# A change to a kernel

A Trainium2 kernel in Tile for eight cores. Each change is traced through the code before it is run; then its result is given, and at the end why.

## The inputs

From the reference program:

~~~python
D_MODEL = 1024
BATCH = 1
SEQ = 512
DEPTH = 1
RWKV_WIDTH = 512
HEAD_DIM = 64
N_HEADS = RWKV_WIDTH // HEAD_DIM
CONV_WIDTH = D_MODEL - RWKV_WIDTH
CONV_KERNEL = 31
CONV_PAD = CONV_KERNEL // 2
DECAY_LORA = 64
ICLR_LORA = 64
GATE_LORA = 160
N_DIR = 2
D_FF = 2816
LN_EPS = 1e-5
GN_EPS = 64e-5
NORM_EPS = 1e-12
DEEPNORM_ALPHA = (2.0 * DEPTH) ** 0.25
DEEPNORM_BETA = (8.0 * DEPTH) ** -0.25
SHIFT_COLS = 3 * RWKV_WIDTH + N_DIR * DECAY_LORA + N_DIR * ICLR_LORA + GATE_LORA
IN_COLS = SHIFT_COLS + 2 * CONV_WIDTH
RWKV_SPLITS = (RWKV_WIDTH, 2 * RWKV_WIDTH, 3 * RWKV_WIDTH,
               3 * RWKV_WIDTH + N_DIR * DECAY_LORA,
               3 * RWKV_WIDTH + N_DIR * DECAY_LORA + N_DIR * ICLR_LORA)
kernel_name = "hybrid_rwkv7_conformer_conv_deepnorm_encoder"
~~~

The reference program's inputs, by name, type and shape, before any split over the cores:

~~~text
x: bfloat16 [1, 512, 1024]
ffn1_w_in: bfloat16 [1, 1024, 5632]
ffn1_w_out: bfloat16 [1, 2816, 1024]
w_in: bfloat16 [1, 1024, 2976]
mu_prev: bfloat16 [1, 1952]
mu_next: bfloat16 [1, 1952]
w0: bfloat16 [1, 2, 512]
w2: bfloat16 [1, 2, 64, 512]
a0: bfloat16 [1, 2, 512]
a2: bfloat16 [1, 2, 64, 512]
g2: bfloat16 [1, 160, 512]
k_k: bfloat16 [1, 512]
k_a: bfloat16 [1, 512]
r_k: bfloat16 [1, 8, 64]
lnx_g: bfloat16 [1, 512]
lnx_b: bfloat16 [1, 512]
conv_dw: bfloat16 [1, 31, 512]
conv_b: bfloat16 [1, 512]
conv_ln_g: bfloat16 [1, 512]
conv_ln_b: bfloat16 [1, 512]
w_out: bfloat16 [1, 1024, 1024]
ffn2_w_in: bfloat16 [1, 1024, 5632]
ffn2_w_out: bfloat16 [1, 2816, 1024]
ln1_g: bfloat16 [1, 1024]
ln1_b: bfloat16 [1, 1024]
ln2_g: bfloat16 [1, 1024]
ln2_b: bfloat16 [1, 1024]
ln3_g: bfloat16 [1, 1024]
ln3_b: bfloat16 [1, 1024]
~~~

## The kernel

This version passes the check below. Parts that the changes do not touch are left out, as marked.

~~~python
import math
import concourse.bass as bass
from concourse import mybir, masks
F32 = mybir.dt.float32
BF = mybir.dt.bfloat16
I32 = mybir.dt.int32
ACT = mybir.ActivationFunctionType
OP = mybir.AluOpType
GROUP = [list(range(8))]
CORES = ("core_a", "core_b", "hbm")
ALPHA = 2.0 ** 0.25
S = math.exp(-0.5)
HID = (128, 128, 96)
def input_shard_spec():
    return {
# ... lines 16 to 19 left out
        "w2": (None, None, None, CORES),
# ... lines 21 to 23 left out
        "k_a": (None, CORES),
        "r_k": (None, CORES, None),
        "lnx_g": (None, CORES),
        "lnx_b": (None, CORES),
# ... lines 28 to 47 stand in the diff
        if self.wps is None:
            self.wps = self.psum.tile([128, 512], F32, name="warm", tag="warm", bufs=1)
# ... lines 50 to 60 stand in the diff
        self.ident = self.sb([128, 128], BF, "ident")
        masks.make_identity(nc, self.ident[:])
        self.it = self.sb([128, 2, 64], I32, "iota")
        g.iota(self.it[:, 0, :], pattern=[[1, 64]], base=0, channel_multiplier=0)
# ... lines 65 to 69 left out
        self.E = self.sb([128, 2, 64], BF, "E")
        v.tensor_tensor(
            self.E[:], self.ident[:, 0:64].unsqueeze(1).broadcast_to([128, 2, 64]),
            self.ident[:, 64:128].unsqueeze(1).broadcast_to([128, 2, 64]), OP.add)
        self.cen = self.sb([128, 64], BF, "cen")
        v.tensor_scalar(self.cen[:], self.E[:, 0, :], -1.0 / 64.0, None, OP.add)
        self.nE = self.sb([128, 64], BF, "nE")
        v.tensor_scalar(self.nE[:], self.E[:, 0, :], -1.0, None, OP.mult)
        self.bd1, self.bd64, self.bd512 = (self.sb([128, 128], BF, n) for n in ("bd1", "bd64", "bd512"))
# ... lines 79 to 82 left out
        self.onerow = self.sb([1, 128], BF, "onerow")
        v.memset(self.onerow[:], 1.0)
    def wkv_consts(self):
        v = self.nc.vector
        t, p = self.it[:, 0, :], self.it[:, 1, :]
        x = self.sb([128, 2, 64], I32, "xor")
        v.tensor_scalar(p, p, 63, None, OP.bitwise_and)
        v.tensor_tensor(x[:, 0, :], t, p, OP.bitwise_xor)
        v.tensor_tensor(x[:, 1, :], t, p, OP.subtract)
        tri = {}
        for nm, op in (("up_s", OP.is_gt), ("up_i", OP.is_ge), ("lo_s", OP.is_lt), ("lo_i", OP.is_le)):
            tri[nm] = self.sb([128, 64], BF, nm)
            v.tensor_scalar(tri[nm][:], x[:, 1, :], 0, None, op)
        self.tri = ((tri["up_i"], tri["up_s"], tri["lo_s"]), (tri["lo_i"], tri["lo_s"], tri["up_s"]))
        self.mpos, self.mneg = self.sb([128, 2, 64], BF, "mpos"), self.sb([128, 2, 64], BF, "mneg")
        self.mrev = self.sb([128, 64], BF, "mrev")
        for sl, a, i, b in ((slice(0, 64), "up_s", "up_i", "lo_s"), (slice(64, 128), "lo_s", "lo_i", "up_s")):
            v.tensor_copy(self.mpos[sl, 0, :], tri[a][sl])
            v.tensor_copy(self.mpos[sl, 1, :], tri[i][sl])
            v.tensor_scalar(self.mrev[sl], tri[b][sl], -1.0, None, OP.mult)
        v.tensor_scalar(self.mneg[:], self.mpos[:], -1.0, None, OP.mult)
        self.lvl = []
        for l in range(6):
            off = self.sb([128, 64], BF, "off%d" % l)
            xs = self.sb([128, 64], I32, "xsh", tag="xsh", bufs=2)
            v.tensor_scalar(xs[:], x[:, 0, :], l, None, OP.arith_shift_right)
            v.tensor_scalar(off[:], xs[:], 1, None, OP.is_equal)
            self.lvl.append(off)
        self.m2 = self.sb([128, 64], BF, "m2")
        v.tensor_tensor(self.m2[:], self.lvl[0][:], self.mrev[:], OP.mult)
    def load_ffn(self, which, split):
        nc, pid = self.nc, self.pid
        wi = self.ins["ffn%d_w_in" % which]
        wo = self.ins["ffn%d_w_out" % which]
        w = self.sb([128, 8, 2, 352], BF, "wup", tag="wup")
        d = self.sb([128, 3, 1024], BF, "wdn", tag="wdn")
        kk = 8 // split
        for q in range(split):
            yield
            for g in range(2):
                nc.sync.dma_start(
                    out=w[:, q * kk:(q + 1) * kk, g, :],
                    in_=wi[0, q * kk * 128:(q + 1) * kk * 128, bass.ds(pid * 352 + 2816 * g, 352)].rearrange("(k p) f -> p k f", p=128))
        yield
        nc.sync.dma_start(out=d[:, 0:2, :], in_=wo[0, 0:256, :].rearrange("(k p) f -> p k f", p=128))
        nc.sync.dma_start(out=d[0:96, 2, :], in_=wo[0, 256:352, :])
        yield w, d
    def load_params(self):
        nc, ins, pid = self.nc, self.ins, self.pid
        P = self.sb([128, 128], BF, "P")
# ... lines 133 to 147 left out
        for nm, src in (("mpl", "mu_prev"), ("mnl", "mu_next")):
# ... lines 149 to 162 left out
        self.w0row = self.sb([1, 128], BF, "w0row")
        nc.gpsimd.dma_start(out=self.w0row[:], in_=ins["w0"][0].rearrange("d c -> (d c)").unsqueeze(0))
        self.P = P
    def load_params_dyn(self):
        r = self.row["mp_r"]
        for i, nm in enumerate(("mu_prev", "mu_next")):
            src = self.ins[nm][0, bass.ds(self.pid * 64, 1088)].rearrange("(j c) -> j c", c=64)[0:17:8]
            self.nc.sync.dma_start(out=self.P[r + 3 * i:r + 3 * i + 3, :].rearrange("p (a b) -> p a b", a=2),
                                   in_=src.unsqueeze(1).broadcast_to([3, 2, 64]))
    def params_transpose(self):
        self.lab = "prm"
        nc = self.nc
        pt = self.ps([128, 1024], BF)
        nc.tensor.transpose(pt[:, 0:128], self.P[:], self.ident[:])
        self.prm = self.sb([128, 128], F32, "prm")
        nc.vector.tensor_copy(self.prm[:], pt[:, 0:128])
    def col(self, name, i=0, sl=slice(0, 128)):
        r = self.row[name] + i
# ... lines 181 to 187 stand in the diff
        v.tensor_tensor(c[:], pair[:, :, 0], pair[:, :, 1], OP.add)
        v.tensor_scalar(c[:], c[:], -1.0, 1.0, OP.mult, OP.add)
        v.tensor_copy(c[64:128, :], pair[64:128, :, 0])
        self.sh1 = self.sb([128, 3, 128], BF, "sh1")
        self.sh2 = self.sb([64, 3, 128], BF, "sh2")
        ef = self.E[:].rearrange("p a b -> p (a b)")
# ... lines 194 to 196 left out
        cl = self.sb([128, 4], F32, "cl")
        a, b = self.row["mpl"], self.row["mnl"]
        v.tensor_tensor(cl[:], self.prm[:, a:a + 4], self.prm[:, b:b + 4], OP.add)
        v.tensor_scalar(cl[:], cl[:], -1.0, 1.0, OP.mult, OP.add)
        lcol = lambda w, j: (cl[:, j:j + 1], self.prm[:, a + j:a + j + 1], self.prm[:, b + j:b + j + 1])[w]
        self.dl = {}
        for j in (0, 2):
            t = self.sb([128, 3, 128], BF, "dl")
# ... lines 205 to 210 left out
        self.dl[3] = t
        self.a2s = self.sb([128, 3, 128], BF, "a2s")
        for w in range(3):
            v.tensor_scalar(self.a2s[:, w, :], self.a2bd[:], lcol(w, 1), None, OP.mult)
# ... lines 215 to 217 left out
        self.dwd = self.sb([128, 16, 64], BF, "dwd")
        self.hdw = hdw = self.sb([128, 16], F32, "hdw")
        r = self.row["dw"]
        v.tensor_scalar(hdw[:], self.prm[:, r:r + 16], 0.5, None, OP.mult)
        self.nkk = self.sb([128, 1], F32, "nkkc")
        v.tensor_scalar(self.nkk[:], self.col("k_k"), -1.0, None, OP.mult)
        self.hka = self.sb([128, 2], F32, "hka")
        v.tensor_scalar(self.hka[:, 0:1], self.col("k_a"), 0.5, None, OP.mult)
        v.tensor_scalar(self.hka[:, 1:2], self.col("k_a"), -0.5, 1.0, OP.mult, OP.add)
        self.ha0 = self.sb([128, 1], F32, "ha0")
        v.tensor_scalar(self.ha0[:], self.col("a0"), 0.5, None, OP.mult)
# ... lines 229 to 236 stand in the diff
        self.wl = self.sb([128, 8, 416], BF, "wl")
        nc.sync.dma_start(out=self.wl[:], in_=wi[0, :, 1536:1952].rearrange("(k p) f -> p k f", p=128))
        self.wm = self.sb([128, 8, 5, 2, 64], BF, "wm")
        for j, base in enumerate((0, 512, 1024, 1952, 2464)):
# ... lines 241 to 244 left out
        self.w2bd = self.sb([128, 128], BF, "w2bd")
        self.a2bd = self.sb([128, 128], BF, "a2bd")
        nc.vector.memset(self.w2bd[:], 0.0)
        nc.vector.memset(self.a2bd[:], 0.0)
        for d in range(2):
            sl = slice(64 * d, 64 * d + 64)
# ... lines 251 to 256 left out
    def after(self, dma, anchor):
        self.tc.add_manual_dep(dma.ins, anchor.ins.name,
                               mybir.DependencyInfo(mybir.DependencyClass.Sync, mybir.DependencyReason.DATA), reason="pace")
    def load_wout(self, anchor):
        self.wo = self.sb([128, 16, 1024], BF, "wo")
        src = self.ins["w_out"][0].rearrange("(r c) f -> c r f", c=64)
        for t in (1, 0):
            for h in range(2):
                for q in range(2):
                    r0 = t * 8 + q * 4
                    d = self.nc.sync.dma_start(out=self.wo[64 * h:64 * h + 64, r0:r0 + 4, :], in_=src[:, r0:r0 + 4, :])
                    self.after(d, anchor)
    def up_tile_bank(self):
        self.lab = "up"
        return self.ps([128, 2, 256], F32, tag="up", bufs=3)
# ... lines 272 to 281 left out
        self.lab = "dn"
# ... lines 283 to 291 left out
    def bcast(self, pairs):
        tc = self.tc
        with tc.collective(replica_groups=GROUP, shared_outs=[d for d, _, _ in pairs], sems=len(pairs)) as cc:
            incs = [cc.remote_dma_broadcast_einops(d, s, remote_sem=sem, **kw) for (d, s, kw), sem in zip(pairs, cc.sems)]
            for (d, _, _), sem, inc in zip(pairs, cc.sems, incs):
# ... lines 297 to 300 left out
        self.lab = "sum"
# ... lines 302 to 311 left out
    def stats(self, zz, n):
        self.lab = "st"
        st = self.ps([128, 2, n])
# ... lines 315 to 326 left out
    def newton(self, var, n, parts=128, floor=1e-12):
        v = self.nc.vector
        if parts == 128:
            v.tensor_scalar(var[:], var[:], floor, None, OP.max)
        y = self.sb([parts, n], F32, "rs")
        t = self.sb([parts, n], F32, "rt")
        v.tensor_scalar(y[:].bitcast(I32), var[:].bitcast(I32), -0.5, 0x5F3759DF, OP.mult, OP.add)
        for _ in range(2):
            v.tensor_tensor(t[:], y[:], y[:], OP.mult)
            v.scalar_tensor_tensor(t[:], var[:], -0.5, t[:], OP.mult, OP.mult)
            v.scalar_tensor_tensor(y[:], t[:], 1.5, y[:], OP.add, OP.mult)
        return y
    def gain_tiles(self, ln, half=False):
        g = self.nc.gpsimd
        out = []
        for nm in ("_g", "_b"):
            t = self.sb([128, 8, 32], BF, ln + nm)
            r = self.row[ln + nm]
            src = self.prm[:, r:r + 8].unsqueeze(2).broadcast_to([128, 8, 32])
            if half:
                g.tensor_scalar(t[:], src, 0.5, None, OP.mult)
            else:
                g.tensor_copy(t[:], src)
            out.append(t)
        return out
    def norm(self, zz, st, n, gains, out):
        v = self.nc.vector
        rs = self.rstd(st, n, 1e-5)
        zc = self.sb([128, 8, n], BF, "zc", tag="zc%d" % n, bufs=1 + (n == 32))
        v.tensor_tensor(zc[:], zz[:, :, 0, :], st[:, 0, :].unsqueeze(1).broadcast_to([128, 8, n]), OP.subtract)
        G, B = gains
# ... lines 358 to 362 left out
    def run(self):
        tc = self.tc
        E = mybir.EngineType
        with tc.manual_schedule(engines={E.PE, E.Activation, E.DVE, E.SP}):
            self.body()
    def body(self):
        nc, ins, tc = self.nc, self.ins, self.tc
# ... lines 370 to 379 left out
        ld = self.load_ffn(1, 4)
# ... lines 381 to 386 left out
        w1, d1 = next(ld)
# ... lines 388 to 410 left out
        h0, h1 = (self.sb([128, 3, 256], BF, "hT", tag="hT", bufs=2) for _ in range(2))
        for j in range(3):
            self.swiglu(banks[j], h0, j)
        def up1(j, xk, w, h):
            b = self.up_tile_bank()
            for k in range(8):
                self.up_mm(b, w, j, k, xk(k))
            self.swiglu(b, h, j)
        x1k = lambda k: xT[1][:, k, :]
        up1(0, x1k, w1, h1)
        send = [self.sb([128, 8, 8, 32], BF, "send", tag="send", bufs=2) for _ in range(2)]
        recv = [self.sb([128, 8, 256], BF, "recv", tag="recv", bufs=2) for _ in range(2)]
# ... lines 423 to 435 stand in the diff
        for m in range(8):
            nc.tensor.transpose(tp[:, 64 * m:64 * m + 64], xo_tok[:, 128 * m:128 * m + 128], self.ident[0:64, 0:64])
        nc.scalar.copy(x_own[:].rearrange("p m h f -> p (m h f)"), tp[:, 0:512])
        self.x1 = [self.sb([128, 8, 32], BF, "x1") for _ in range(2)]
        self.x1a = [self.sb([128, 8, 8, 32], BF, "x1a", tag="xa", bufs=2) for _ in range(2)]
        lraw = [self.sb([128, 4, 32], BF, "lraw") for _ in range(2)]
        lall = [self.sb([128, 8, 4, 32], BF, "lall", tag="lall", bufs=2) for _ in range(2)]
        rep = dict(repeat="R p f -> S p R f")
# ... lines 444 to 448 left out
        def ln1_tail(h, zz):
            st = self.stats(zz, 32)
            self.norm(zz, st, 32, self.gains[1], [self.x1[h][:]])
        def ln1_lora(h):
            lp = self.ps([128, 4, 32])
            for j, n in enumerate((128, 128, 128, 32)):
# ... lines 455 to 458 left out
            return [(fl3(self.x1a[h]), fl2(self.x1[h]), rep), (fl3(lall[h]), fl2(lraw[h]), rep)]
        nc.gpsimd.memset(lraw[0][:, 3, :], 0.0)
        nc.gpsimd.memset(lraw[1][:, 3, :], 0.0)
        self.mixer_buffers()
        self.chunk_tiles()
        zz = ln1_head(0)
        self.down(h1, d1, send[1], range(2), "aa")
# ... lines 466 to 536 stand in the diff
        self.warm(3)
        st = []
        for h in range(2):
            st.append(self.stats(zz[h], 32))
            self.warm(1)
        for h in range(2):
            self.norm(zz[h], st[h], 32, self.gains[2], [x2[h][:]])
        nc.scalar.preload_act_table(ACT.Silu)
        self.bcast([(fl3(x2a[h]), fl2(x2[h]), rep) for h in range(2)])
        self.warm(15)
        send = [self.sb([128, 8, 8, 32], BF, "send", tag="send", bufs=2) for _ in range(2)]
        recv = [self.sb([128, 8, 256], BF, "recv", tag="recv", bufs=2) for _ in range(2)]
        hh = [self.sb([128, 3, 256], BF, "hT", tag="hT", bufs=2) for _ in range(2)]
# ... lines 550 to 560 left out
        def ln3_norm(h, zz):
            st = self.stats(zz, 32)
# ... lines 563 to 573 left out
        def store(h):
            o = self.outs[0][0]
            for a in range(4):
                eng = (nc.sync, nc.scalar)[a % 2]
# ... lines 578 to 595 left out
    th = None
    def mixer_buffers(self):
        g = self.nc.gpsimd
        self.raw = [self.sb([128, 516], BF, "raw") for _ in range(3)]
# ... lines 600 to 605 left out
        self.lora = self.sb([128, 4, 516], BF, "lora")
        g.memset(self.lora[:, :, 0:1], 0.0)
        g.memset(self.lora[:, :, 513:516], 0.0)
    def project(self, h, js):
        self.lab = "pj"
        nc = self.nc
        if 4 in js:
            self.th = self.sb([128, 256], BF, "th")
        th = self.th
        for j in js:
            p = self.ps([128, 256])
            for k in range(8):
                self.anchor = self.mm(p[:], self.wm[:, k, j, :, :].rearrange("p a c -> p (a c)"), self.x1a[h][:, :, k, :],
# ... lines 619 to 633 stand in the diff
        p = self.ps([128, 512])
        self.mm(p[:], self.sh1[:, j, :], self.raw[j][:, 1:513], start=True, stop=False)
        self.mm(p[:], self.sh2[:, j, :], self.raw[j][0:64, 2:514], start=False, stop=True)
        return p
    def lshift(self, j, n, mats):
        p = self.ps([128, 512])
        for w, off in enumerate((1, 0, 2)):
            self.mm(p[0:n], mats[0:n, w, :], self.lora[0:n, j, off:off + 512], start=(w == 0), stop=(w == 2))
        return p
    def chunk_tiles(self):
        sb = self.sb
        self.GR = ((0, 192), (192, 512))
        self.SUB = ((0, 1, 2), (3, 4, 5), (6, 7))
        self.vt = [sb([128, len(ns), 64], BF, "vt") for ns in self.SUB]
        self.XS = [sb([128, 64], BF, "XS") for _ in range(8)]
        g = self.nc.gpsimd
        g.memset(self.XS[0][0:64], 0.0)
        g.memset(self.XS[7][64:128], 0.0)
        self.rkd = sb([128, 512], BF, "rkd")
        self.vb = [sb([128, b - a], BF, "vb") for a, b in self.GR]
# ... lines 654 to 759 stand in the diff
            p = self.ps([128, 512])
            for i, off in enumerate((1, 0, 2)):
                self.mm(p[0:n], self.dl[j][0:n, i, :], self.lora[0:n, j, off:off + 512], start=(i == 0), stop=(i == 2))
            s.activation(gd[0:n, half, :], p[0:n], ACT.Tanh, scale=0.5)
            v.tensor_scalar(gd[0:n, half, :], gd[0:n, half, :], 1.0, None, OP.add)
        yield
        gp = self.ps([128, 256])
        for h in range(2):
            self.mm(gp[D[h]], self.g2h[:, 0, :], gd[:, 0, 256 * h:256 * h + 256], start=True, stop=False)
            self.mm(gp[D[h]], self.g2h[0:32, 1, :], gd[0:32, 1, 256 * h:256 * h + 256], start=False, stop=True)
        s.copy(self.gate[:], gp[:])
        yield
# ... lines 772 to 778 stand in the diff
            self.mm(bp[D[h]], self.rkb[:], self.rkd[:, 256 * h:256 * h + 256])
        v.tensor_tensor(self.bon[:], bp[:], self.vfull[:], OP.mult)
        v.tensor_scalar(self.bon[:], self.bon[:], self.col("lnx_b"), None, OP.add)
        v.tensor_tensor(self.bon[:], self.bon[:], self.gate[:], OP.mult)
        v.tensor_scalar(self.gate[:], self.gate[:], self.col("lnx_g"), None, OP.mult)
# ... lines 784 to 792 stand in the diff
                    self.mm(cp[D[h]], self.dwd[:, j, :], self.u[:, 256 * h + 2 * j:256 * h + 2 * j + 256], start=(j == 0), stop=(j == 15))
            yield
# ... lines 795 to 804 stand in the diff
        N = len(ns)
        ar = gr["ar"]
        o = ns[0] - gr["c0"] // 64
        ch = lambda t, d, i: t[D[d], 64 * (o + i):64 * (o + i) + 64]
        E0 = self.E[:, 0, :]
        bN = lambda t: t.unsqueeze(1).broadcast_to([128, N, 64])
        bufs = dict(M=2, MT=2, T=2, lt=5)
        def t64(name):
            if name in bufs:
                return sb([128, N, 64], BF, name, tag="%s_%d" % (name, si), bufs=bufs[name])[:]
            return sb([128, N, 64], BF, name)[:]
        pairs = [(i, d) for i in range(N) for d in range(2)]
        ab, ak = sb([128, N, 2, 64], BF, "ab"), sb([128, N, 2, 64], BF, "ak")
        f2 = lambda ap: ap.rearrange("p a t -> p (a t)")
        for dst, src, msk in ((ab, gr["be"], self.mneg), (ak, gr["kap"], self.mpos)):
# ... lines 820 to 824 left out
            if dst is ab:
# ... lines 826 to 828 left out
                M, MT = t64("M"), t64("MT")
# ... lines 830 to 839 left out
        bt, kt, vt = t64("bt"), t64("kt"), self.vt[si]
# ... lines 841 to 857 left out
        for l in range(1, 6):
# ... lines 859 to 865 left out
            if l < 5:
# ... lines 867 to 871 left out
                M = M2
# ... lines 873 to 878 left out
            MT = MT2
            yield
        for _ in sd:
            pass
        MX = sb([128, N, 2, 64], BF, "MX")
# ... lines 884 to 889 left out
        for d, off in ((0, 63), (1, 0)):
# ... lines 891 to 896 left out
        GT, H, R = t64("GT"), t64("H"), t64("R")
        v.tensor_tensor(GT, p[:], dW, OP.add)
        p = self.ps([128, N, 64])
        for i, d in pairs:
            self.mm(p[D[d], i, :], bt[D[d], i, :], MX[D[d], i, 1, :], start=True, stop=False)
            self.mm(p[D[d], i, :], kt[D[d], i, :], vt[D[d], i, :], start=False, stop=True)
        s.copy(H, p[:])
        p = self.ps([128, N, 64])
        for i, d in pairs:
            self.mm(p[D[d], i, :], MX[D[d], i, 0, :], ab[D[d], i, 1, :])
        v.tensor_tensor(R, p[:], ar[:, o:o + N, 1, :], OP.add)
        for i, n in enumerate(ns):
            self.ab[n], self.ak[n], self.MX[n] = ab[:, i, 1, :], ak[:, i, 1, :], MX[:, i, 1, :]
            self.GT[n], self.H[n], self.R[n] = GT[:, i, :], H[:, i, :], R[:, i, :]
        yield
# ... lines 912 to 946 stand in the diff
        yf = Y[:].rearrange("p n t -> p (n t)")
        s.activation(y2[:], yf, ACT.Square)
        v.tensor_tensor(yg[:], yf, self.gate[:], OP.mult)
        self.warm(1)
        st = self.ps([128, 256])
        self.mm(st[:], self.bd64[:], y2[:])
        var = sb([128, 256], F32, "gv")
        s.activation(var[:], st[:], ACT.Ln, bias=self.gneps[:])
        s.activation(var[:], var[:], ACT.Exp, scale=-0.5)
        v.tensor_tensor(yg[:], yg[:], var[:], OP.mult)
# ... lines 957 to 975 stand in the diff
        mean, var = sb([128, 32], F32, "cmean"), sb([128, 32], F32, "cvar")
        v.tensor_copy(mean[:], st[:, 0, :])
        v.tensor_tensor(var[:], mean[:], mean[:], OP.mult)
        yield
        v.tensor_tensor(var[:], st[:, 1, :], var[:], OP.subtract)
        v.tensor_scalar(var[:], var[:], 0.0, 1e-5, OP.max, OP.add)
        yield
        y, t = sb([128, 32], F32, "crs"), sb([128, 32], F32, "crt")
        v.tensor_scalar(y[:].bitcast(I32), var[:].bitcast(I32), -0.5, 0x5F3759DF, OP.mult, OP.add)
        zc = sb([128, 8, 32], BF, "czc")
        b = lambda t: t[:].unsqueeze(1).broadcast_to([128, 8, 32])
        v.tensor_tensor(zc[:], crecv[:], b(mean), OP.subtract)
        yield
        for _ in range(2):
# ... lines 990 to 992 left out
            yield
            v.scalar_tensor_tensor(y[:], t[:], 1.5, y[:], OP.add, OP.mult)
            yield
        G, B = self.gains["c"]
        v.tensor_tensor(zc[:], zc[:], b(y), OP.mult)
        yield
        v.tensor_tensor(zc[:], zc[:], G[:], OP.mult)
        v.tensor_tensor(zc[:], zc[:], B[:], OP.add)
        yield
        th = sb([128, 8, 32], BF, "cth")
        s.activation(th[:], zc[:], ACT.Tanh)
        yield
        self.yc = sb([128, 8, 32], BF, "yc")
# ... lines 1006 to 1015 stand in the diff
                    first = t == 1 and m == 0 and r == 0
# ... lines 1017 to 1022 stand in the diff
~~~

## The check

Each version is built for the chip and then run in the instruction-level simulator with its race detector on. The run must end, and the outputs must be finite and agree with the reference within bounds. A version can fail by a data race, a semaphore race, a deadlock, NaN or inf, wrong values, a read of memory that it has not written, or a refusal by the build. The simulator fills memory that was never written with NaN and refuses most reads of bytes that still belong to an earlier tile. Tile gives a tile its slot at its first write; tiles of one tag take their slots in the order in which the code first writes them, while other ready work may be reordered; a deadlock over slots is found when the kernel is built.

## Change 1, to the kernel above

~~~diff
--- before.py
+++ after.py
@@ -28,20 +28,92 @@
         "conv_dw": (None, None, CORES),
         "conv_b": (None, CORES),
     }
+class Model:
+    def __init__(self):
+        self.clock = dict(pe=0.0, v=0.0, s=0.0, g=0.0)
+        self.ready, self.read, self.stage = {}, {}, 0.0
+    def op(self, eng, cost, outs, ins, hop=0.16):
+        t = self.clock[eng]
+        for n in ins:
+            t = max(t, self.ready.get(n, 0.0) + hop)
+        t += cost
+        self.clock[eng] = t
+        for n in outs:
+            self.ready[n] = max(t, self.ready.get(n, 0.0))
+        for n in ins:
+            self.read[n] = max(t, self.read.get(n, 0.0))
+        if eng in "vs":
+            self.stage = max(self.stage, t)
+class Eng:
+    def __init__(self, model, key, real):
+        self.model, self.key, self.real = model, key, real
+    def __getattr__(self, name):
+        f = getattr(self.real, name)
+        def call(*a, **k):
+            aps = [x for x in list(a) + list(k.values()) if hasattr(x, "tensor")]
+            n = 1
+            for d in aps[0].shape[1:]:
+                n *= d
+            wide = any(x.dtype == F32 for x in aps)
+            rate = {"v": 1.04 if wide else 0.52, "s": 0.83, "g": 2.2}[self.key]
+            self.model.op(self.key, 0.07 + n * rate / 1000.0, [aps[0].tensor.name], [x.tensor.name for x in aps[1:]])
+            return f(*a, **k)
+        return call
+class Thread:
+    def __init__(self, name, gen, tag):
+        self.name, self.gen, self.tag, self.ready, self.wait, self.done = name, gen, tag, 0.0, (), False
 class Kernel:
     def __init__(self, tc, ins, outs, pool, psum):
         self.tc, self.nc, self.ins, self.outs = tc, tc.nc, ins, outs
         self.pool, self.psum = pool, psum
         self.n = 0
+        self.model = m = Model()
+        self.v, self.s, self.g = (Eng(m, k, e) for k, e in (("v", self.nc.vector), ("s", self.nc.scalar), ("g", self.nc.gpsimd)))
+        self.ring = {}
+    def sched(self, threads):
+        m = self.model
+        by = {t.name: t for t in threads}
+        live = list(threads)
+        while live:
+            can = [t for t in live if all(by[w].done for w in t.wait)]
+            when = lambda t: max([t.ready] + [by[w].ready for w in t.wait])
+            now = m.clock["pe"]
+            t = next((t for t in can if when(t) <= now + 0.03), None)
+            if t is None:
+                t = min(can, key=when)
+                gap = when(t) - now
+                n = int(gap * 0.8 / 0.11)
+                if n:
+                    self.warm(n, 256)
+                m.clock["pe"] = max(m.clock["pe"], when(t))
+            m.stage = 0.0
+            self.ptag = t.tag
+            try:
+                r = next(t.gen)
+                t.wait = tuple(r or ())
+            except StopIteration:
+                t.done = True
+                live.remove(t)
+                t.wait = ()
+            t.ready = m.stage
+        self.ptag = "g"
+    ptag = "g"
     def sb(self, shape, dtype=BF, name=None, tag=None, bufs=1):
         self.n += 1
         name = (name or "t") + "_%d" % self.n
         if tag:
             return self.pool.tile(shape, dtype, name=name, tag=tag, bufs=bufs)
         return self.pool.tile(shape, dtype, name=name)
-    def ps(self, shape, dtype=F32, tag="g", bufs=4):
+    def ps(self, shape, dtype=F32, tag=None, bufs=None):
         self.n += 1
-        return self.psum.tile(shape, dtype, name="%s_%d" % (self.lab, self.n), tag=tag, bufs=bufs)
+        tag = tag or self.ptag
+        bufs = {"g": 4, "up": 3}[tag]
+        t = self.psum.tile(shape, dtype, name="%s_%d" % (self.lab, self.n), tag=tag, bufs=bufs)
+        ring = self.ring.setdefault(tag, [])
+        ring.append(t[:].tensor.name)
+        if len(ring) > bufs:
+            self.model.ready[ring[-1]] = self.model.read.get(ring[-1 - bufs], 0.0)
+        return t
     lab = "p"
     wps = None
     def warm(self, n, cols=512):
@@ -50,11 +122,18 @@
         for _ in range(n):
             self.mm(self.wps[:, 0:cols], self.ident[:], self.ident[:].unsqueeze(1).broadcast_to([128, cols // 128, 128]))
     def mm(self, out, lhsT, rhs, start=True, stop=True, check=True):
+        cols = 1
+        for d in rhs.shape[1:]:
+            cols *= d
+        o = out.tensor.name
+        m = self.model
+        m.clock["pe"] = max(m.clock["pe"], m.ready.get(o, 0.0) if start and stop is False else 0.0)
+        m.op("pe", max(cols, 64) * 0.00046, [o], [lhsT.tensor.name, rhs.tensor.name])
         return self.nc.tensor.matmul(out, lhsT, rhs, start=start, stop=stop, skip_group_check=not check)
     def evac(self, eng, out, in_):
         if eng == "v":
-            return self.nc.vector.tensor_copy(out, in_)
-        return self.nc.scalar.copy(out, in_)
+            return self.v.tensor_copy(out, in_)
+        return self.s.copy(out, in_)
     def consts(self):
         nc = self.nc
         v, g = nc.vector, nc.gpsimd
@@ -181,7 +260,7 @@
         return self.prm[sl, r:r + 1]
     def derived(self):
         nc = self.nc
-        v, g = nc.vector, nc.gpsimd
+        v = nc.gpsimd
         rkv = slice(self.row["mp_r"], self.row["mp_r"] + 6)
         c = self.sb([128, 3], F32, "cmix")
         pair = self.prm[:, rkv].rearrange("p (two j) -> p j two", two=2)
@@ -229,8 +308,8 @@
         self.rkb = self.sb([128, 64], BF, "rkb")
         v.tensor_scalar(self.rkb[:], self.bd1[:, 0:64], 0.0, self.col("r_k"), OP.mult, OP.add)
     def conv_taps(self):
-        for j in range(16):
-            self.nc.scalar.mul(self.dwd[:, j, :], self.E[:, 0, :], self.hdw[:, j:j + 1])
+        self.nc.gpsimd.tensor_tensor(self.dwd[:], self.E[:, 0, :].unsqueeze(1).broadcast_to([128, 16, 64]),
+                                     self.hdw[:].unsqueeze(2).broadcast_to([128, 16, 64]), OP.mult)
     def load_mixer(self):
         nc, ins, pid = self.nc, self.ins, self.pid
         wi = ins["w_in"]
@@ -423,13 +502,12 @@
         flat = lambda t: t[:].rearrange("p s m f -> p s (m f)")
         self.down(h0, d1, send[0], range(4))
         self.a2a(recv[0][:], flat(send[0]))
+        self.wkv_consts()
+        up1(1, x1k, w1, h1)
         self.params_transpose()
-        up1(1, x1k, w1, h1)
-        self.wkv_consts()
         up1(2, x1k, w1, h1)
         nc.scalar.preload_act_table_set("natural_log_exp_and_others")
-        self.gains = {i: self.gain_tiles("ln%d" % i) for i in (1, 2, 3)}
-        self.gains["c"] = self.gain_tiles("conv_ln", True)
+        self.gains = {1: self.gain_tiles("ln1")}
         self.gneps = self.sb([128, 1], F32, "gneps")
         nc.gpsimd.memset(self.gneps[:], 64e-5)
         tp = self.ps([128, 1024], BF)
@@ -466,71 +544,94 @@
         ln1_tail(0, zz)
         self.down(h1, d1, send[1], range(2, 4), "aa")
         self.warm(2)
+        self.derived()
         self.bcast([(recv[1][:], flat(send[1]), dict(rearrange="R p S f -> S p R f"))] + ln1_lora(0))
-        self.derived()
+        self.conv_taps()
+        for i in (2, 3):
+            self.gains[i] = self.gain_tiles("ln%d" % i)
+        self.gains["c"] = self.gain_tiles("conv_ln", True)
         self.warm(6)
         zz = ln1_head(1)
         self.project(0, (1,))
         ln1_tail(1, zz)
-        self.conv_taps()
+        nc.scalar.preload_act_table_set("exp_and_others")
         self.project(0, (0, 2))
+        self.lora_in(0, lall[0])
         self.bcast(ln1_lora(1))
-        nc.scalar.preload_act_table_set("exp_and_others")
-        self.lora_in(0, lall[0])
-        pa = self.prep(0)
-        next(pa)
-        self.project(0, (4,))
-        next(pa)
-        self.project(0, (3,))
-        next(pa)
-        next(pa)
-        pb = self.prep(1)
-        self.lora_in(1, lall[1])
-        self.project(1, (1,))
-        next(pa)
-        next(pb)
-        self.project(1, (0,))
-        next(pa, None)
-        next(pb)
-        self.project(1, (2,))
-        self.load_wout(self.anchor)
-        ga = self.grp
-        next(pb)
-        wa = self.wkv(0, ga, "v", "a")
-        next(pb)
-        next(wa)
-        next(pb)
-        next(wa)
-        next(pb, None)
-        ld = self.load_ffn(2, 2)
-        for r in ld:
-            pass
-        w2, d2 = r
-        def filler():
+        m = self.model
+        t0 = max(m.clock.values())
+        for k in m.clock:
+            m.clock[k] = t0
+        m.ready[self.x1a[1][:].tensor.name] = t0 + 2.2
+        m.ready[lall[1][:].tensor.name] = t0 + 3.0
+        self.Yt = None
+        def proj1(j):
+            self.project(1, (j,))
+            yield
+        def lora1():
+            self.lora_in(1, lall[1])
+            yield
+        def loads():
+            yield ("p0", "p1", "p2")
+            self.load_wout(self.anchor)
+            for r in self.load_ffn(2, 2):
+                pass
+            self.w2d = r
+        def conv():
+            self.project(0, (4,))
+            yield
+            self.project(0, (3,))
+            yield ("p0", "p1", "p2")
             self.project(1, (4,))
             yield
             self.project(1, (3,))
             yield
             yield from self.conv()
             yield from self.gates()
+            yield ("R0", "R1", "J0", "J1")
             yield from self.bonus()
-        fl = filler()
-        def first():
-            yield from wa
+            yield from self.conv_ln()
+            nc.scalar.preload_act_table_set("natural_log_exp_and_others")
+            yield
+            yield from self.out_proj(1, lambda: self.yc)
+        def fwd():
+            yield ("S0",)
+            for i in range(7):
+                self.step(0, i, i + 1)
+                yield {2: ("S1",), 5: ("S2",)}.get(i)
+        def bwd():
+            yield ("S2",)
+            for i in range(7, 0, -1):
+                self.step(1, i, i - 1)
+                yield {6: ("S1",), 3: ("S0",)}.get(i)
+        def ybase():
             for i in range(3):
-                self.step(0, i, i + 1)
-                yield
-        live = [first(), self.wkv(1, self.grp, "a", "a"), self.wkv(2, self.grp, "a", "a")]
-        while live:
-            for q in list(live):
-                if next(q, 0) == 0:
-                    live.remove(q)
-            if next(fl, 0) == 0:
-                self.warm(1)
-        for _ in fl:
+                yield ("S%d" % i,)
+                self.y_base(i)
+            yield
+        P = self.prep
+        pj = {j: Thread("p%d" % j, proj1(j), "g") for j in range(3)}
+        lo = Thread("L", lora1(), "g")
+        for j in range(3):
+            pj[j].ready = t0 + 2.2
+        lo.ready = t0 + 3.0
+        one, zero = P(1), P(0)
+        for k, w_ in (("D", "L"), ("K", "p1"), ("A", "L")):
+            one[k].wait = (w_,)
+        one["R"].wait = ("p0", "p2")
+        def wkv(i):
+            yield ("J%d" % min(i, 1),)
+            yield from self.wkv(i, self.grp[min(i, 1)], *("va", "aa", "aa")[i])
+        th = [Thread("bwd", bwd(), "g"), Thread("fwd", fwd(), "g"), Thread("loads", loads(), "g"),
+              pj[1], lo, one["D"], one["K"], one["A"], pj[0], pj[2], one["R"], one["J"]]
+        th += [Thread("S1", wkv(1), "g"), Thread("S2", wkv(2), "g")]
+        th += list(zero.values()) + [Thread("S0", wkv(0), "up")]
+        th += [Thread("Y", ybase(), "up"), Thread("conv", conv(), "up")]
+        self.sched(th)
+        w2, d2 = self.w2d
+        self.rwkv_out()
+        for _ in self.out_proj(0, lambda: self.yrecv):
             pass
-        self.rwkv_out(self.conv_ln())
-        self.out_proj(0, self.yrecv)
         x2 = [self.sb([128, 8, 32], BF, "x2") for _ in range(2)]
         x2a = [self.sb([128, 8, 8, 32], BF, "x2a", tag="xa", bufs=2) for _ in range(2)]
         zz = [self.residual(self.mix[h][:], self.x1[h][:], 32) for h in range(2)]
@@ -619,15 +720,15 @@
                                       start=(k == 0), stop=(k == 7))
             o = 256 * h
             if j == 4:
-                nc.scalar.activation(th[:], p[:], ACT.Tanh, scale=0.5)
+                self.s.activation(th[:], p[:], ACT.Tanh, scale=0.5)
             elif j == 3:
-                nc.vector.scalar_tensor_tensor(self.u[0:64, o + 15:o + 271], th[0:64], 1.0, p[0:64], OP.add, OP.mult)
-                nc.vector.scalar_tensor_tensor(self.u[64:128, o + 14:o + 270], th[64:128], 1.0, p[64:128], OP.add, OP.mult)
+                self.v.scalar_tensor_tensor(self.u[0:64, o + 15:o + 271], th[0:64], 1.0, p[0:64], OP.add, OP.mult)
+                self.v.scalar_tensor_tensor(self.u[64:128, o + 14:o + 270], th[64:128], 1.0, p[64:128], OP.add, OP.mult)
             else:
-                nc.vector.tensor_copy(self.raw[j][0:64, o + 1:o + 257], p[0:64])
-                nc.scalar.copy(self.raw[j][64:128, o + 2:o + 258], p[64:128])
+                self.v.tensor_copy(self.raw[j][0:64, o + 1:o + 257], p[0:64])
+                self.s.copy(self.raw[j][64:128, o + 2:o + 258], p[64:128])
     def lora_in(self, h, lall):
-        self.nc.vector.tensor_copy(
+        self.v.tensor_copy(
             self.lora[:, :, 1 + 256 * h:257 + 256 * h].rearrange("p j (r f) -> p j r f", f=32),
             lall[:].rearrange("p r j f -> p j r f"))
     def shift(self, j):
@@ -654,106 +755,132 @@
         self.vfull = sb([128, 256], BF, "vfull")
         self.gate = sb([128, 256], BF, "gate")
         self.bon = sb([128, 256], F32, "bon")
+        self.grp = [{}, {}]
         self.ab, self.ak, self.MX, self.GT, self.H, self.R = ([None] * 8 for _ in range(6))
     def prep(self, gi):
-        nc = self.nc
-        v, s, g = nc.vector, nc.scalar, nc.gpsimd
+        v, s, g = self.v, self.s, self.g
         D = (slice(0, 64), slice(64, 128))
         sb = self.sb
         c0, c1 = self.GR[gi]
         w = c1 - c0
         nch = w // 64
-        alias = dict(rb="wd", ath="sq", be="kraw", beh="kb", kap="a", kah="ka")
+        alias = dict(be="kraw", beh="kb", kap="a", kah="ka")
         T = lambda name: sb([128, w], BF, name, tag="p%d_%s" % (gi, alias.get(name, name)))[:]
         TT = lambda o, a_, b_: v.tensor_tensor(o, a_, b_, OP.mult)
-        def lsh(j, n, mats):
+        G = self.grp[gi]
+        G["c0"] = c0
+        n64 = lambda t: t.rearrange("p (n t) -> p n t", t=64)
+        def lsh(j, mats):
             p = self.ps([128, w])
             for i, off in enumerate((1, 0, 2)):
-                self.mm(p[0:n], mats[0:n, i, :], self.lora[0:n, j, off + c0:off + c1], start=(i == 0), stop=(i == 2))
+                self.mm(p[:], mats[:, i, :], self.lora[:, j, off + c0:off + c1], start=(i == 0), stop=(i == 2))
             return p
         def sh(j):
             p = self.ps([128, w])
             self.mm(p[:], self.sh1[:, j, :], self.raw[j][:, 1 + c0:1 + c1], start=True, stop=False)
             self.mm(p[:], self.sh2[:, j, :], self.raw[j][0:64, 2 + c0:2 + c1], start=False, stop=True)
             return p
-        p = lsh(0, 128, self.dl[0])
-        wd = T("wd")
-        s.activation(wd, p[:], ACT.Tanh)
-        yield
-        sig = sb([64, nch, 128], BF, "sig")
-        for i0 in range(0, nch, 4):
-            n = min(4, nch - i0)
-            lw = self.ps([64, n, 128])
-            for i in range(n):
-                self.mm(lw[:, i, :], wd[:, 64 * (i0 + i):64 * (i0 + i) + 64], self.w2bd[:], start=True, stop=False)
-                self.mm(lw[:, i, :], self.onerow[:, 0:64], self.w0row[:], start=False, stop=True)
-            s.activation(sig[:, i0:i0 + n, :], lw[:], ACT.Tanh, scale=0.5)
-        v.tensor_scalar(sig[:], sig[:], 0.5, 0.5, OP.mult, OP.add)
-        yield
-        kp = sh(1)
-        sq, kraw, kb = T("sq"), T("kraw"), T("kb")
-        s.activation(sq, kp[:], ACT.Square, scale=self.nkk[:])
-        v.tensor_scalar(kraw, kp[:], self.nkk[:], None, OP.mult)
-        v.tensor_copy(kb, kp[:])
-        yield
-        ex = [self.ps([128, w]) for _ in range(3)]
-        for i in range(nch):
+        def decay():
+            self.lab = "dec"
+            p = lsh(0, self.dl[0])
+            wd = T("wd")
+            s.activation(wd, p[:], ACT.Tanh)
+            yield
+            sig = sb([64, nch, 128], BF, "sig")
+            for i0 in range(0, nch, 4):
+                n = min(4, nch - i0)
+                lw = self.ps([64, n, 128])
+                for i in range(n):
+                    self.mm(lw[:, i, :], wd[:, 64 * (i0 + i):64 * (i0 + i) + 64], self.w2bd[:], start=True, stop=False)
+                    self.mm(lw[:, i, :], self.onerow[:, 0:64], self.w0row[:], start=False, stop=True)
+                s.activation(sig[:, i0:i0 + n, :], lw[:], ACT.Tanh, scale=0.5)
+            v.tensor_scalar(sig[:], sig[:], 0.5, 0.5, OP.mult, OP.add)
+            yield
+            ex = [self.ps([128, w]) for _ in range(3)]
             for t in range(3):
-                for d in range(2):
-                    self.mm(ex[t][D[d], 64 * i:64 * i + 64], sig[:, i, D[d]], self.tri[d][t][0:64, 0:64])
-        e_in, e_ex, e_rest, e_inv = (T(n) for n in ("e_in", "e_ex", "e_rest", "e_inv"))
-        s.activation(e_ex, ex[1][:], ACT.Exp, scale=-S)
-        s.activation(e_in, ex[0][:], ACT.Exp, scale=-S)
-        s.activation(e_inv, ex[0][:], ACT.Exp, scale=S)
-        s.activation(e_rest, ex[2][:], ACT.Exp, scale=-S)
-        n2 = self.ps([64, nch])
-        for i in range(nch):
-            self.mm(n2[:, i:i + 1], sq[0:64, 64 * i:64 * i + 64], self.bd1[0:64, 0:1])
-        n2s = sb([64, nch], F32, "n2s")
-        v.tensor_scalar(n2s[:], n2[:], 1e-24, None, OP.max)
-        y = self.newton(n2s, nch, 64, 1e-24)
-        yb = sb([64, nch], BF, "yb")
-        v.tensor_copy(yb[:], y[:])
-        yield
-        p = lsh(1, 128, self.a2s)
-        ath = T("ath")
-        s.activation(ath, p[:], ACT.Tanh, bias=self.ha0[:], scale=0.5)
-        rb_ps = self.ps([128, w])
-        for i in range(nch):
-            self.mm(rb_ps[:, 64 * i:64 * i + 64], yb[:, i:i + 1].broadcast_to([64, 128]), self.E[0:64, 0, :])
-        nkk, nka, a, ka, kd = (T(n) for n in ("nkk", "nka", "a", "ka", "kd"))
-        TT(nkk, kraw, rb_ps[:])
-        v.tensor_scalar(a, ath, 0.5, 0.5, OP.mult, OP.add)
-        v.tensor_scalar(ka, ath, self.hka[:, 0:1], self.hka[:, 1:2], OP.mult, OP.add)
-        TT(nka, nkk, a)
-        TT(kd, kb, ka)
-        yield
-        rp = sh(0)
-        rb = T("rb")
-        s.copy(rb, rp[:])
-        vp = sh(2)
-        vb = self.vb[gi]
-        s.copy(vb[:], vp[:])
-        n64 = lambda t: t.rearrange("p (n t) -> p n t", t=64)
-        ar = sb([128, nch, 2, 64], BF, "ar")
-        be, kap, beh, kah = (T(n) for n in ("be", "kap", "beh", "kah"))
-        TT(ar[:, :, 0, :], n64(nkk), n64(e_ex))
-        TT(be, nka, e_inv)
-        TT(ar[:, :, 1, :], n64(rb), n64(e_in))
-        TT(kap, kd, e_inv)
-        TT(beh, nka, e_rest)
-        TT(kah, kd, e_rest)
-        g.tensor_tensor(self.rkd[:, c0:c1], rb, kd, OP.mult)
-        self.grp = dict(ar=ar, be=be, kap=kap, beh=beh, kah=kah, e_in=e_in, vb=vb, c0=c0)
-        if gi == 0:
-            g.tensor_copy(self.vfull[0:64, 0:192], vb[0:64, :])
-        else:
-            g.tensor_copy(self.vfull[0:64, 192:256], vb[0:64, 0:64])
-            g.tensor_copy(self.vfull[64:128, :], vb[64:128, 64:320])
+                for i in range(nch):
+                    for d in range(2):
+                        self.mm(ex[t][D[d], 64 * i:64 * i + 64], sig[:, i, D[d]], self.tri[d][t][0:64, 0:64])
+            for n, t, c in (("e_inv", 0, S), ("e_ex", 1, -S), ("e_in", 0, -S), ("e_rest", 2, -S)):
+                G[n] = T(n)
+                s.activation(G[n], ex[t][:], ACT.Exp, scale=c)
+        def keys():
+            self.lab = "key"
+            kp = sh(1)
+            sq, kraw, kb = T("sq"), T("kraw"), T("kb")
+            s.activation(sq, kp[:], ACT.Square, scale=self.nkk[:])
+            v.tensor_scalar(kraw, kp[:], self.nkk[:], None, OP.mult)
+            v.tensor_copy(kb, kp[:])
+            G["kb"] = kb
+            yield
+            n2 = self.ps([64, nch])
+            for i in range(nch):
+                self.mm(n2[:, i:i + 1], sq[0:64, 64 * i:64 * i + 64], self.bd1[0:64, 0:1])
+            n2s = sb([64, nch], F32, "n2s")
+            v.tensor_scalar(n2s[:], n2[:], 1e-24, None, OP.max)
+            yield
+            y, t, yb = sb([64, nch], F32, "rs"), sb([64, nch], F32, "rt"), sb([64, nch], BF, "yb")
+            v.tensor_scalar(y[:].bitcast(I32), n2s[:].bitcast(I32), -0.5, 0x5F3759DF, OP.mult, OP.add)
+            yield
+            for i in range(2):
+                v.tensor_tensor(t[:], y[:], y[:], OP.mult)
+                yield
+                v.scalar_tensor_tensor(t[:], n2s[:], -0.5, t[:], OP.mult, OP.mult)
+                yield
+                v.scalar_tensor_tensor((y, yb)[i][:], t[:], 1.5, y[:], OP.add, OP.mult)
+                yield
+            rb_ps = self.ps([128, w])
+            for i in range(nch):
+                self.mm(rb_ps[:, 64 * i:64 * i + 64], yb[:, i:i + 1].broadcast_to([64, 128]), self.E[0:64, 0, :])
+            G["nkk"] = T("nkk")
+            TT(G["nkk"], kraw, rb_ps[:])
+        def iclr():
+            self.lab = "icl"
+            p = lsh(1, self.a2s)
+            ath = T("ath")
+            s.activation(ath, p[:], ACT.Tanh, bias=self.ha0[:], scale=0.5)
+            a, ka = T("a"), T("ka")
+            v.tensor_scalar(a, ath, 0.5, 0.5, OP.mult, OP.add)
+            v.tensor_scalar(ka, ath, self.hka[:, 0:1], self.hka[:, 1:2], OP.mult, OP.add)
+            G["a"], G["ka"] = a, ka
+            yield
+        def rv():
+            self.lab = "rv"
+            vp = sh(2)
+            vb = G["vb"] = self.vb[gi]
+            s.copy(vb[:], vp[:])
+            if gi == 0:
+                g.tensor_copy(self.vfull[0:64, 0:192], vb[0:64, :])
+            else:
+                g.tensor_copy(self.vfull[0:64, 192:256], vb[0:64, 0:64])
+                g.tensor_copy(self.vfull[64:128, :], vb[64:128, 64:320])
+            yield
+            rp = sh(0)
+            rb = G["rb"] = T("rb")
+            s.copy(rb, rp[:])
+        def join():
+            yield tuple(n + str(gi) for n in "DKAR")
+            nkk, a, ka, kb, rb = (G[n] for n in ("nkk", "a", "ka", "kb", "rb"))
+            nka, kd = T("nka"), T("kd")
+            ar = G["ar"] = sb([128, nch, 2, 64], BF, "ar")
+            TT(nka, nkk, a)
+            TT(ar[:, :, 0, :], n64(nkk), n64(G["e_ex"]))
+            TT(kd, kb, ka)
+            be = G["be"] = T("be")
+            TT(be, nka, G["e_inv"])
+            TT(ar[:, :, 1, :], n64(rb), n64(G["e_in"]))
+            kap = G["kap"] = T("kap")
+            TT(kap, kd, G["e_inv"])
+            beh, kah = G["beh"], G["kah"] = T("beh"), T("kah")
+            g.tensor_tensor(beh, nka, G["e_rest"], OP.mult)
+            g.tensor_tensor(kah, kd, G["e_rest"], OP.mult)
+            g.tensor_tensor(self.rkd[:, c0:c1], rb, kd, OP.mult)
+        return {k: Thread(k + str(gi), f(), "g") for k, f in
+                (("D", decay), ("K", keys), ("A", iclr), ("R", rv), ("J", join))}
     def gates(self):
         self.lab = "gate"
         nc = self.nc
-        v, s = nc.vector, nc.scalar
+        v, s = self.v, self.s
         D = (slice(0, 64), slice(64, 128))
         gd = self.sb([128, 8, 256], BF, "gd", tag="xT", bufs=2)[:].rearrange("p a b -> p (a b)")[:, 0:1024].rearrange("p (a b) -> p a b", a=2)
         for half, (j, n) in enumerate(((2, 128), (3, 32))):
@@ -772,7 +899,7 @@
     def bonus(self):
         self.lab = "bon"
         nc = self.nc
-        v = nc.vector
+        v = self.v
         D = (slice(0, 64), slice(64, 128))
         bp = self.ps([128, 256])
         for h in range(2):
@@ -784,9 +911,9 @@
         yield
     def conv(self):
         self.lab = "cv"
-        s = self.nc.scalar
+        s = self.s
         D = (slice(0, 64), slice(64, 128))
-        cp = self.ps([128, 256], tag="up", bufs=3)
+        cp = self.ps([128, 256])
         for j0 in range(0, 16, 4):
             for j in range(j0, j0 + 4):
                 for h in range(2):
@@ -795,10 +922,11 @@
         csend, self.crecv = self.sb([128, 256], BF, "csend"), self.sb([128, 8, 32], BF, "crecv")
         s.activation(csend[:], cp[:], ACT.Identity, bias=self.col("conv_b"))
         self.a2a(self.crecv[:], csend[:].rearrange("p (s f) -> p s f", f=32))
+        self.model.ready[self.crecv[:].tensor.name] = self.model.clock["s"] + 3.0
         yield
     def wkv(self, si, gr, e0, e1):
         nc = self.nc
-        v, s, g = nc.vector, nc.scalar, nc.gpsimd
+        v, s, g = self.v, self.s, self.g
         D = (slice(0, 64), slice(64, 128))
         sb = self.sb
         ns = self.SUB[si]
@@ -912,35 +1040,26 @@
     def step(self, d, n, to):
         self.lab = "stp"
         sl = (slice(0, 64), slice(64, 128))[d]
-        p = self.ps([128, 64], tag=("up", "g")[d], bufs=(3, 4)[d])
+        p = self.ps([128, 64])
         self.mm(p[sl], self.E[sl, 0, :], self.H[n][sl], start=True, stop=False)
         self.mm(p[sl], self.GT[n][sl], self.XS[n][sl], start=False, stop=True)
         self.evac("va"[d], self.XS[to][sl], p[sl])
-    def rwkv_out(self, cl):
+    def y_base(self, si):
+        self.lab = "Y"
+        if si == 0:
+            self.Y = self.ps([128, 4, 64])
+        D = (slice(0, 64), slice(64, 128))
+        for i, n in enumerate(self.SUB[si]):
+            o = self.Y[D[n // 4], n % 4, :]
+            self.mm(o, self.MX[n], self.ab[n], start=(n % 4 == 0), stop=False, check=False)
+            self.mm(o, self.vt[si][:, i, :], self.ak[n], start=False, stop=False, check=False)
+    def rwkv_out(self):
         self.lab = "Y"
         nc = self.nc
-        v, s, g = nc.vector, nc.scalar, nc.gpsimd
+        v, s = nc.vector, nc.scalar
         D = (slice(0, 64), slice(64, 128))
         sb = self.sb
-        Y = self.ps([128, 4, 64], tag="up", bufs=3)
-        for i in range(7):
-            if i >= 3:
-                self.step(0, i, i + 1)
-            self.step(1, 7 - i, 6 - i)
-            if i == 0:
-                for n in range(8):
-                    o = Y[D[n // 4], n % 4, :]
-                    vt = [self.vt[k][:, n - ns[0], :] for k, ns in enumerate(self.SUB) if n in ns][0]
-                    self.mm(o, self.MX[n], self.ab[n], start=(n % 4 == 0), stop=False, check=False)
-                    self.mm(o, vt, self.ak[n], start=False, stop=False, check=False)
-            else:
-                self.warm(1, 256)
-            next(cl, None)
-            next(cl, None)
-            next(cl, None)
-        for _ in cl:
-            pass
-        nc.scalar.preload_act_table_set("natural_log_exp_and_others")
+        Y = self.Y
         for n in (3, 4, 2, 5, 1, 6, 0, 7):
             self.mm(Y[D[n // 4], n % 4, :], self.XS[n][:], self.R[n], start=False, stop=(n in (0, 7)), check=False)
         y2, yg = sb([128, 256], BF, "y2"), sb([128, 256], F32, "yg")
@@ -957,19 +1076,18 @@
         ysend, self.yrecv = sb([128, 256], BF, "ysend"), sb([128, 8, 32], BF, "yrecv")
         v.tensor_tensor(ysend[:], yg[:], self.bon[:], OP.add)
         self.a2a(self.yrecv[:], ysend[:].rearrange("p (s f) -> p s f", f=32))
-        self.out_proj(1, self.yc)
-        self.warm(2)
+        self.warm(10, 256)
     def conv_ln(self):
         self.lab = "cln"
         nc = self.nc
-        v, s = nc.vector, nc.scalar
+        v, s = self.v, self.s
         sb = self.sb
         crecv = self.crecv
         cz = sb([128, 8, 2, 32], BF, "cz")
         v.tensor_copy(cz[:, :, 0, :], crecv[:])
         v.tensor_tensor(cz[:, :, 1, :], crecv[:], crecv[:], OP.mult)
         yield
-        st = self.ps([128, 2, 32], tag="up", bufs=3)
+        st = self.ps([128, 2, 32])
         for r in range(8):
             self.mm(st[:], self.bd512[:], cz[:, r], start=(r == 0), stop=(r == 7))
         yield
@@ -1006,10 +1124,11 @@
         v.scalar_tensor_tensor(self.yc[:], th[:], 1.0, zc[:], OP.add, OP.mult)
         yield
     def out_proj(self, t, src):
-        self.lab = "op"
         D = (slice(0, 64), slice(64, 128))
+        src = src()
         if t == 1:
-            self.mix = [self.ps([128, 8, 32], tag="up", bufs=3) for _ in range(2)]
+            self.lab = "mix"
+            self.mix = [self.ps([128, 8, 32], tag="up") for _ in range(2)]
         for m in range(8):
             for r in range(8):
                 for h in range(2):
@@ -1017,6 +1136,7 @@
                     last = t == 0 and m == 7 and r == 7
                     self.mm(self.mix[h][:, m, :], self.wo[D[h], 8 * t + r, 128 * m:128 * m + 128], src[D[h], r, :],
                             start=first, stop=last, check=False)
+            yield
 def kernel(tc, ins, outs):
     with tc.sbuf_pool(name="sbuf", bufs=1) as pool, tc.psum_pool(name="psum", bufs=1) as psum:
         Kernel(tc, ins, outs, pool, psum).run()
~~~

### Trace

1. The diff, in order.
- `Model`, `Eng`, `Thread` and `sched` are new: a build-time clock that picks which generator is advanced next. It emits only `self.warm`.
- `ps` takes `self.ptag` as its default tag ("g" 4, "up" 3). `mm` and `evac` feed the model.
- `derived` moves from VectorE to GpSimd. `conv_taps` becomes one GpSimd `tensor_tensor` into `dwd`.
- `wkv_consts`, `params_transpose`, the gains, `derived` and the table preload move.
- The body becomes threads: `proj1`, `lora1`, `loads`, `conv`, `fwd`, `bwd`, `ybase`, the pieces of `prep`, and `wkv`.
- `prep` splits into D, K, A, R and J. Aliases `rb`/`wd` and `ath`/`sq` go, and `beh`, `kah` run on GpSimd.
- `Y` is allocated in `y_base`, tag "up". `out_proj` becomes a generator.

2. Does the scheduler terminate? `live` shrinks on each `StopIteration`, and `min(can, ...)` fails only if every live thread waits on an unfinished one. The graph is: p0..p2 and L free; D1 and A1 on L; K1 on p1; R1 on p0, p2; J on D, K, A, R; S0 on J0; S1, S2 on J1; fwd on S0, S1, S2; bwd on S2, S1, S0; Y on S0, S1, S2; conv on p0..p2, then R and J; loads on p0..p2. It is acyclic. Names match: `"J%d" % min(i, 1)` gives J0, J1, J1, equal to `k + str(gi)`. `tuple(r or ())` turns a bare yield into no wait.

3. Step indices. fwd: i=0,1,2 read `H[0..2]`, then S1 is awaited; i=3,4,5, then S2; i=6 writes `XS[7][0:64]`. bwd: 7, 6, then S1; 5, 4, 3, then S0; 2, 1, the last writing `XS[0][64:128]`. `XS[0][0:64]` and `XS[7][64:128]` keep their memsets. With `SUB` = (0,1,2), (3,4,5), (6,7), each read follows its writer.

4. Is anything read before it is traced? `conv` waits for p0..p2 but not for L, while `gates` reads `self.lora` columns up to 514, whose second half `lora_in(1, ...)` writes. Is L certain to precede it? `lo.ready = t0 + 3.0`. Each `proj1` issues 8 matmuls of 256 columns, 8 × 0.118 = 0.94 µs on the model clock, and the first cannot begin before t0+2.2+0.16. Three finish beyond t0+5.1. L stands before `conv` in the list and is taken once `when <= now + 0.03`. So L is traced before `conv` passes its p wait.

5. `self.wo` must exist before `out_proj(1, ...)`. `loads` needs p0..p2; `conv` reaches that call after R0, R1, J0, J1, and J1 implies K1, thus p1. `loads` is third in the list, with a readiness no later than the p threads'. It comes first.

6. Group 0 of `prep` has no waits on threads outside it. It reads `raw` columns 1..193 and `lora` columns 0..193. `project(0, (1,))`, `project(0, (0, 2))` and `lora_in(0, ...)` write columns through 256 or 257 before `sched`. Group 1 ends at 513, behind p0..p2 and L.

7. Aliases in join: `be` takes `kraw`'s slot, `beh` takes `kb`'s, `kap` takes `a`'s, `kah` takes `ka`'s. Last reads: `kraw` in `TT(G["nkk"], kraw, ...)`, which is in K; `a` in `TT(nka, nkk, a)`; `kb` and `ka` in `TT(kd, kb, ka)`. All precede the new first writes, so one slot each suffices. Dropping two aliases costs 2 × (192+320) × 2 = 2048 bytes per partition. The total cannot be formed from the printed lines.

8. PSUM slots: g 4 + up 3 + warm 1 = 8 banks. In "g", `decay` holds three `ex` tiles at once, emitted and read between one pair of yields. A step, `keys` or `iclr` tile is evacuated before its thread yields.

Could S1 and S2 hold "g" tiles across a yield while D0, later in the list, wants three? The printed `wkv` parts allocate one `p` and consume it before the next. The middle lines are left out, so this remains open.

9. "up": `conv` holds `cp` over its yields while S0 rotates through the remaining two slots. Later `conv_ln` holds `st` across a yield, then `mix` takes two. `Y` is allocated only after S0 ends: Y + mix[0] + mix[1] = 3, exactly the count. After that `rwkv_out` allocates only from "g", since `self.ptag = "g"` is restored, and `out_proj(0, ...)` reuses `mix`. If `mix` were taken before S0 ended, S0 would run on one slot; one tile at a time still moves in the printed parts.

10. The `Y` accumulation is now spread over three calls. si=0 writes n=0 with `start=True` on partitions 0-63; si=1 writes n=3, then n=4 with start on 64-127; si=2 writes 6, 7. The Trainium skill's PSUM page says a first matmul clears bits over its bank and the quadrants written. n=4 clears only quadrants 2 and 3, so columns 0-3 of the lower half survive. Other matmuls in between go to other banks.

11. GpSimd operands. The same page bars GpSimd from PSUM. `derived` reads `prm`, copied to SBUF by `params_transpose`. `beh`, `kah`, `rkd`, `vfull` and `dwd` have SBUF operands only. `g` is no longer bound in `derived`; its left-out lines cannot be checked for that name. Pool order across cores is covered, because these are tracked tiles and each operation stays on its own partitions.

12. Activation tables: `conv` preloads the log set after its own `Tanh`, and after J0 and J1, which contain every other `Tanh`. What follows on ScalarE before `rwkv_out` is copies, and then `Square`, `Ln` and `Exp`. No function misses its set.

13. Values: `keys` spells out `newton` with floor 1e-24 and two rounds, the second writing bf16 `yb`, which equals the former copy. `dwd` is E times `hdw`, the product the sixteen scalar multiplies gave. `gains[1]` exists before `ln1_tail(0, zz)`; 2, 3 and "c" come before their `norm` and `conv_ln`.

14. Weighing: the riskiest access is the PSUM rotation under the new interleaving, above all D0's three tiles beside S1 and S2, and "up" filled exactly by `Y` and `mix`. The latter closes because `y_base` allocates `Y` only after the S0 wait. Remaining doubt is a slot deadlock inside left-out `wkv` lines. The forecast is a pass.

Verdict before the run: it passes the check (chance of passing: 69 in 100).

### Result

The version passed the check.

## Why change 1 passed

A near version read memory that it had not written, or went out of bounds:

~~~text
concourse.bass_interp.WorkerFailure: Worker process crashed during simulation: 1 (exit code 1), 2 (exit code 1), 3 (exit code 1), 4 (exit code 1), 5 (exit code 1), 6 (exit code 1), 7 (exit code 1), 8 (exit code 1)
Worker 1 raised RuntimeError: Attempt to read data for sbuf tensor raw_93_524 (id: 78) accessed memory that's partially uninitialized
(The other workers' errors are in this exception's `raised`, and on stderr.)
~~~

From that version to this one:

~~~diff
--- before.py
+++ after.py
@@ -566,13 +566,14 @@
         m.ready[lall[1][:].tensor.name] = t0 + 3.0
         self.Yt = None
-        def second():
-            for j in (1, 0, 2):
-                self.project(1, (j,))
-                if j == 0:
-                    self.lora_in(1, lall[1])
-                yield
+        def proj1(j):
+            self.project(1, (j,))
+            yield
+        def lora1():
+            self.lora_in(1, lall[1])
+            yield
+        def loads():
+            yield ("p0", "p1", "p2")
             self.load_wout(self.anchor)
-            ld = self.load_ffn(2, 2)
-            for r in ld:
+            for r in self.load_ffn(2, 2):
                 pass
             self.w2d = r
@@ -581,5 +582,5 @@
             yield
             self.project(0, (3,))
-            yield ("second",)
+            yield ("p0", "p1", "p2")
             self.project(1, (4,))
             yield
@@ -610,15 +611,19 @@
             yield
         P = self.prep
-        late = Thread("second", second(), "g")
-        late.ready = t0 + 2.2
-        one = P(1)
-        for k in one:
-            one[k].wait = ("second",) if k[0] != "K" else ()
-        zero = P(0)
+        pj = {j: Thread("p%d" % j, proj1(j), "g") for j in range(3)}
+        lo = Thread("L", lora1(), "g")
+        for j in range(3):
+            pj[j].ready = t0 + 2.2
+        lo.ready = t0 + 3.0
+        one, zero = P(1), P(0)
+        for k, w_ in (("D", "L"), ("K", "p1"), ("A", "L")):
+            one[k].wait = (w_,)
+        one["R"].wait = ("p0", "p2")
         def wkv(i):
             yield ("J%d" % min(i, 1),)
             yield from self.wkv(i, self.grp[min(i, 1)], *("va", "aa", "aa")[i])
-        th = [late, Thread("bwd", bwd(), "g"), Thread("fwd", fwd(), "g")]
-        th += list(one.values()) + [Thread("S1", wkv(1), "g"), Thread("S2", wkv(2), "g")]
+        th = [Thread("bwd", bwd(), "g"), Thread("fwd", fwd(), "g"), Thread("loads", loads(), "g"),
+              pj[1], lo, one["D"], one["K"], one["A"], pj[0], pj[2], one["R"], one["J"]]
+        th += [Thread("S1", wkv(1), "g"), Thread("S2", wkv(2), "g")]
         th += list(zero.values()) + [Thread("S0", wkv(0), "up")]
         th += [Thread("Y", ybase(), "up"), Thread("conv", conv(), "up")]
~~~

Threads are traced in an order that a build-time clock picks, and a read traced ahead of its write cannot wait for that write. The easiest break is group 1 of `prep`. `sh(1)` reads `self.raw[1]` columns 193 to 513 (`c0` = 192, `c1` = 512), while `project(0, ...)` writes only through column 256 or 257. The rest, but for the edge column 513, comes from `project(1, (1,))`, now thread `p1`. `for k, w_ in (("D", "L"), ("K", "p1"), ("A", "L"))` makes K1 wait for it, and `one["R"].wait = ("p0", "p2")` covers the other two.

The near version gave K1 `()` as its wait, and the thread `second` had `late.ready = t0 + 2.2`. K1 started with ready 0.0, so `sched`, whose clock stood at t0, took it ahead of `second` and traced the read of half-written `raw[1]`. The message says `raw_93_524` was "partially uninitialized". It does not print the index, but K1 is the only group 1 reader that skipped `second`, and group 0 reads only columns that `project(0, ...)` and the edge setup cover, so it is `raw[1]`.

The deciding rule comes from the code (`sched` obeys only `wait`, `ready` against its clock, and list order) and from the message's uninitialized-read check. `gates` has no wait on L; the model times and list order keep L ahead of `conv`.

The trace in hindsight. Step 2 decided it, by listing "K1 on p1", with step 6 giving the columns; step 4 closed the unguarded `lora` read.

False or loosely put:
- Step 4, "`lora` columns up to 514": the last slice is 2:514, so the last column read is 513.
- Step 8, "between one pair of yields": the `ex` part of `decay` runs from its last yield to the end of the generator.
- Step 9, "holds `st` across a yield", understates: two yields lie between its allocation and `st[:, 1, :]`.
- Step 12, "J0 and J1, which contain every other `Tanh`": `join` has none; `decay` and `iclr` hold them, and J waits for both.

The pass settles the slot doubt of step 8, the space of step 7 and the hidden names of step 11. Steps 8 and 11 rested on left-out lines. Step 11's reason for Pool order, that each operation stays on its own partitions, is false: the Q7 cores are counted from the operand's start partition, and `c[64:128, :]` starts at 64, so other cores rewrite those partitions than the ones that wrote them just before. The simulator's pass does not show what a chip does there.

To carry over. When a build-time scheduler chooses the order in which a kernel's generators are traced, check for each thread that a `wait`, or ready times plus list order, puts every writer of the columns it reads ahead of it.
